# A change to a kernel

A Trainium2 kernel in Tile. Each change is traced through the code before it is run; then its result is given, and at the end why.

## The inputs

From the reference program:

~~~python
D_MODEL = 1024
BATCH = 1
SEQ = 256
DEPTH = 2
D_FF = 2816
D_POOL = 256
POOL_WINDOWS = (2, 4, 8, 16)
POOL_GROUP = D_POOL // len(POOL_WINDOWS)
D_CONV = 256
CONV_WIDTH = 3
NA_HEADS = 8
NA_HEAD_DIM = 64
D_NA = NA_HEADS * NA_HEAD_DIM
D_MIX = D_POOL + D_CONV + D_NA
GRID_W = 64
NA_ROWS = 8
NA_COLS = 16
D_IN = D_POOL + 3 * D_CONV + 3 * D_NA
ALPHA = (2.0 * DEPTH) ** 0.25
BETA = (8.0 * DEPTH) ** -0.25
LN_EPS = 1e-5
NEG_INF = -1e30
kernel_name = "hybrid_pool_conv_natten_encoder"
_drawn_inputs = setup_inputs
def setup_inputs(seed: int = 0) -> dict:
    key = jax.random.key(seed)
    ks = jax.random.split(key, 16)
    L, D, F = DEPTH, D_MODEL, D_FF
    nrm = lambda k, shp: jax.random.normal(k, shp, jnp.float32)
    x = nrm(ks[0], (BATCH, SEQ, D))
    ffn1_w_gate = nrm(ks[1], (L, D, F)) * D ** -0.5
    ffn1_w_up = nrm(ks[2], (L, D, F)) * D ** -0.5
    ffn1_w_down = nrm(ks[3], (L, F, D)) * (BETA * F ** -0.5)
    ffn2_w_gate = nrm(ks[4], (L, D, F)) * D ** -0.5
    ffn2_w_up = nrm(ks[5], (L, D, F)) * D ** -0.5
    ffn2_w_down = nrm(ks[6], (L, F, D)) * (BETA * F ** -0.5)
    col_scale = jnp.concatenate([
        jnp.ones((D_POOL + 2 * D_CONV,), jnp.float32),
        jnp.full((D_CONV,), BETA, jnp.float32),
        jnp.ones((2 * D_NA,), jnp.float32),
        jnp.full((D_NA,), BETA, jnp.float32)])
    w_in = nrm(ks[7], (L, D, D_IN)) * D ** -0.5 * col_scale
    pool_w = nrm(ks[8], (L, len(POOL_WINDOWS), POOL_GROUP, POOL_GROUP)) * POOL_GROUP ** -0.5
    pool_scale = 1.0 + 0.1 * nrm(ks[9], (L, D_POOL))
    conv_w = nrm(ks[10], (L, CONV_WIDTH, D_CONV)) * CONV_WIDTH ** -0.5
    rpb = 0.02 * nrm(ks[11], (L, NA_HEADS, 2 * NA_ROWS - 1, 2 * NA_COLS - 1))
    w_out = nrm(ks[12], (L, D_MIX, D)) * (BETA * D_MIX ** -0.5)
    ln_g = 1.0 + 0.05 * nrm(ks[13], (L, 3, D))
    ln_b = 0.02 * nrm(ks[14], (L, 3, D))
    return {"x": x,
            "ffn1_w_gate": ffn1_w_gate, "ffn1_w_up": ffn1_w_up, "ffn1_w_down": ffn1_w_down,
            "ffn2_w_gate": ffn2_w_gate, "ffn2_w_up": ffn2_w_up, "ffn2_w_down": ffn2_w_down,
            "w_in": w_in, "pool_w": pool_w, "pool_scale": pool_scale, "conv_w": conv_w,
            "rpb": rpb, "w_out": w_out, "ln_g": ln_g, "ln_b": ln_b}
def setup_inputs(seed=0):
    import zlib
    import numpy as np
    out = dict(_drawn_inputs(seed))
    spreads = {}
    factors = {'pool_scale': 2.667, 'rpb': 64.0}
    for name, (base, spread) in spreads.items():
        noise = np.random.default_rng([zlib.crc32(name.encode()), seed]).standard_normal(out[name].shape)
        drawn = base * np.exp(spread * noise) if base else spread * noise
        out[name] = __import__('jax').numpy.asarray(drawn.astype(out[name].dtype))
    for name, factor in factors.items():
        out[name] = (out[name] * factor).astype(out[name].dtype)
    return out
~~~

## The kernel

This version passes the check below. Parts that the changes do not touch are left out, as marked.

~~~python
import math
from contextlib import ExitStack
import concourse.bass as bass
import concourse.tile as tile
from concourse import mybir
from concourse.masks import make_identity
from concourse._compat import with_exitstack
F32 = mybir.dt.float32
F32R = mybir.dt.float32r
AF = mybir.ActivationFunctionType
ALU = mybir.AluOpType
AX = mybir.AxisListType
PSUM = bass.MemoryType.PSUM
P = 128
SEQ = 256
NT = SEQ // P
D = 1024
KC = D // P
DFF = 2816
DEPTH = 2
HEADS = 8
HD = 64
GRID = 64
ROWS = SEQ // GRID
NA_COLS = 16
WINDOWS = (2, 4, 8, 16)
PADL = 8
ALPHA = (2.0 * DEPTH) ** 0.25
EPS = 1e-5
NEG = -1e30
QB = GRID // 2
KW = QB + NA_COLS // 2
KOFF = GRID - KW
WIN = KW + NA_COLS // 2
TABW = WIN + QB - 1
TAB0 = QB - NA_COLS // 2
W_SLOTS = 22
RAW_SLOTS = 6
PZ = 4
ORDER = (0, 1, 4, 5, 6, 7, 2, 3)
_BACC = {"dynamic_dma_scratch_size": 1024}
FINE = 4
LN_TR = (4.5, 7.2)
GB_AT = 45.0
H_TR = 4.1
U_TR = 2.6
POOL_AT = 22.0
A_S = 1.5
A_STEP = 0.8
A_NORM = 3.6
A_TR = 2.2
A_PV = 1.4
BIAS_AT = A_S + A_STEP + A_NORM + A_TR + 0.6
LAND = 6.0
LOWER = 0.9
MM512 = 0.218
MM256 = 0.1095
class Pacer:
    def __init__(self, units, fetch, upper, lower):
        self.clock = 0.0
        self.hooks = []
        self.count = 0
        self.plan = units
        self.fetch, self.upper, self.lower = fetch, upper, lower
        self.asked = self.next = self.split = 0
        self.raws = {}
        self.pending = []
        self.live = {}
        self.limit = W_SLOTS // 2
        self.stop = len(units)
    def at(self, delay, tag, fn):
        self.hooks.append((self.clock + delay, self.count, tag, fn))
        self.count += 1
    def run(self, due):
        while True:
            found = sorted((h for h in self.hooks if due(h)), key=lambda h: (h[0], h[1]))
            if not found:
                return
            self.hooks.remove(found[0])
            found[0][3]()
    def step(self, us):
        self.clock += us
        self.run(lambda h: h[0] <= self.clock)
        while self.pending and self.pending[0][0] + LOWER <= self.clock:
            self.finish_split()
        if self.next < self.stop and len(self.live) < self.limit and self.next in self.raws:
            if self.raws[self.next][1] + LAND <= self.clock:
                self.start_split()
    def need(self, tag):
        self.run(lambda h: h[2] == tag)
    def request(self, most=RAW_SLOTS):
        while most and self.asked < len(self.plan) and self.asked - self.split < RAW_SLOTS:
            _, src, shape = self.plan[self.asked]
            self.raws[self.asked] = (self.fetch(src, shape), self.clock)
            self.asked += 1
            most -= 1
    def start_split(self):
        key, _, shape = self.plan[self.next]
        raw, _ = self.raws.pop(self.next)
        self.live[key] = self.upper(raw, shape)
        self.pending.append((self.clock, key, raw))
        self.next += 1
    def finish_split(self):
        _, key, raw = self.pending.pop(0)
        self.lower(raw, *self.live[key])
        self.split += 1
        self.request()
    def get(self, key):
        while key not in self.live:
            assert len(self.live) < self.limit, (key, list(self.live))
            if self.next not in self.raws:
                self.finish_split()
            self.start_split()
        while any(p[1] == key for p in self.pending):
            self.finish_split()
        return self.live[key]
    def free(self, key):
        del self.live[key]
@with_exitstack
def encoder_kernel(
    ctx: ExitStack,
    tc: tile.TileContext,
    x, f1g, f1u, f1d, f2g, f2u, f2d,
    w_in, pool_w, pool_scale, conv_w, rpb, w_out, ln_g, ln_b,
    out,
):
    nc = tc.nc
    PE, ACT, DVE, POOL, SP = nc.tensor, nc.scalar, nc.vector, nc.gpsimd, nc.sync
    cp = ctx.enter_context(tc.tile_pool(name="cp", bufs=1))
    rawp = ctx.enter_context(tc.tile_pool(name="rawp", bufs=RAW_SLOTS))
    wp = ctx.enter_context(tc.tile_pool(name="wp", bufs=W_SLOTS))
    hp = ctx.enter_context(tc.tile_pool(name="hp", bufs=6))
    xp = ctx.enter_context(tc.tile_pool(name="xp", bufs=1))
    tp = ctx.enter_context(tc.tile_pool(name="tp", bufs=5))
    ap_ = ctx.enter_context(tc.tile_pool(name="ap", bufs=6))
    bp = ctx.enter_context(tc.tile_pool(name="bp", bufs=1))
    sp = ctx.enter_context(tc.tile_pool(name="sp", bufs=4))
    ps_acc = ctx.enter_context(tc.tile_pool(name="ps_acc", bufs=4, space=PSUM))
    ps_mm = ctx.enter_context(tc.tile_pool(name="ps_mm", bufs=4, space=PSUM))
    ctx.enter_context(tc.manual_schedule(engines={PE.engine, ACT.engine, DVE.engine, POOL.engine, SP.engine}))
    counter = [0]
    def nm(s):
        counter[0] += 1
        return f"{s}_{counter[0]}"
    def f32(t):
        return t.bitcast(F32)
    def dram(ap, offset, dims):
        return bass.AP(tensor=ap.tensor, offset=ap.offset + offset, ap=dims)
    def mirrored(v):
        dims = [list(d) for d in v.ap]
        step, n = dims[-1]
        dims[-1] = [-step, n]
        return bass.AP(tensor=v.tensor, offset=v.offset + (n - 1) * step, ap=dims)
    def halves(n):
        return [slice(i * n // 2, (i + 1) * n // 2) for i in range(2)]
    def bank(tag="mm"):
        pool = ps_mm if tag == "mm" else ps_acc
        return pool.tile([P, 512], F32, tag=tag, name=nm(tag))
    def shaped(t, shape):
        return t.rearrange("p (a b) -> p a b", a=shape[0])
    def new_raw(shape):
        return shaped(rawp.tile([P, 1024], F32, tag="raw", name=nm("raw")), shape)
    def new_parts(shape):
        return [shaped(wp.tile([P, 1024], F32R, tag="w", name=nm(n)), shape) for n in ("whi", "wlo")]
    def fetch(src, shape):
        raw = new_raw(shape)
        SP.dma_start(raw, src)
        return raw
    def parts(raw, hi, lo):
        if pc.split >= FINE:
            return [(raw, hi, lo)]
        return [(raw[:, h], hi[:, h], lo[:, h]) for h in range(raw.shape[1])]
    def upper(raw, shape):
        hi, lo = new_parts(shape)
        for r, u, _ in parts(raw, hi, lo):
            ACT.copy(u, r)
        return hi, lo
    def lower(raw, hi, lo):
        for r, u, d in parts(raw, hi, lo):
            DVE.tensor_tensor(d, r, f32(u), ALU.subtract)
    def col_units(key, w, c0, cols):
        k = 1024 // cols
        return [
            (
                (*key, i),
                w[i * k * P : (i + 1) * k * P, c0 : c0 + cols].rearrange("(k p) c -> p k c", p=P),
                (k, cols),
            )
            for i in range(KC // k)
        ]
    def row_unit(key, w, f):
        return [((*key, f), w[f * P : (f + 1) * P, :].rearrange("p (a b) -> p a b", a=2), (2, 512))]
    NCH = DFF // P
    NPAIR = NCH // 2
    TAIL = 3
    GROUPS = range(1, NCH // 4)
    LAST = 2 * (NPAIR - 1)
    def ffn_plan(key, wg, wu, wd):
        def down(fs):
            return [u for f in fs for u in row_unit((*key, "d"), wd, f)]
        units = col_units((*key, "g", 0), wg, 0, 512) + col_units((*key, "u", 0), wu, 0, 512)
        for q in GROUPS:
            units += col_units((*key, "g", q), wg, q * 512, 512) + down(behind(q)[0])
            units += col_units((*key, "u", q), wu, q * 512, 512) + down(behind(q)[1])
        for k, w in (("g", wg), ("u", wu)):
            units += col_units((*key, k, "last"), w, LAST * P, 256)
        return units + down(range(NCH - 2 * TAIL, NCH))
    def behind(q):
        return [[4 * q - 4, 4 * q - 3], [4 * q - 2, 4 * q - 1]]
    PROJ = {"q0": 1024, "k0": 1536, "q1": 1280, "k1": 1792, "gc": 512, "h": 768}
    def mixer_plan(key, wi, wo):
        units = col_units((*key, "v"), wi, 2048, 512) + col_units((*key, "ug"), wi, 0, 512)
        for name, c0 in PROJ.items():
            units += col_units((*key, name), wi, c0, 256)
        for c in ORDER:
            units += row_unit((*key, "o"), wo, c)
        return units
    units, starts = [], [0]
    for l in range(DEPTH):
# ... lines 220 to 223 left out
        ):
            units += part
            starts.append(len(units))
    pc = Pacer(units, fetch, upper, lower)
    xs = [xp.tile([P, D], F32, tag=f"x{t}", name=nm("x")) for t in range(NT)]
    def load_x(t, k0, n, queue):
        c = slice(k0 * P, (k0 + n) * P)
        queue.dma_start(xs[t][:, c], x[0, t * P : (t + 1) * P, c])
    key0, src0, shape0 = units[0]
    first = [new_raw(shape0), *new_parts(shape0)]
    load_x(0, 0, 2, SP)
    load_x(1, 0, 2, ACT)
    for h, queue in enumerate((SP, ACT)):
        queue.dma_start(first[0][:, h], src0[:, h])
    for t in range(NT):
        load_x(t, 2, 2, SP)
    ident = cp.tile([P, P], F32, tag="ident", name="ident")
    make_identity(nc, ident)
    zeros = tp.tile([P, 512], F32, tag="t", name="zeros").bitcast(mybir.dt.bfloat16)
    DVE.memset(zeros, 0.0)
    idle = bank("acc")
    def keep_warm(n):
        for _ in range(n):
            PE.matmul(idle, zeros[:, 0:P], zeros[:, 0:512], start=True, stop=True)
    half_t = cp.tile([P, 1], F32, tag="half", name="half_t")
    POOL.memset(half_t, -0.5)
    def new_xT():
        hi = xp.tile([P, KC, SEQ], F32R, tag="xhi", name=nm("xhi"))
        lo = xp.tile([P, KC, SEQ], F32R, tag="xlo", name=nm("xlo"))
        return hi, lo
    def transpose_x(t, k0, n, xT, tag="mm"):
        ts = slice(t * P, (t + 1) * P)
        tr = bank(tag).rearrange("p (a b) -> p a b", a=4)[:, 0:n]
        for j in range(n):
            PE.transpose(tr[:, j, :], xs[t][:, (k0 + j) * P : (k0 + j + 1) * P], ident)
        ks = slice(k0, k0 + n)
        ACT.copy(xT[0][:, ks, ts], tr)
        DVE.tensor_tensor(xT[1][:, ks, ts], tr, f32(xT[0][:, ks, ts]), ALU.subtract)
    def x_stat(ps, key, cols, t, xT, free):
        k = 1024 // cols
        ts = slice(t * P, (t + 1) * P)
        for i in range(KC // k):
            x_stat_unit(ps, key, i, cols, ts, xT)
            if free:
                pc.free((*key, i))
            if i < KC // k - 1:
                pc.step(3 * k * MM512)
    def x_stat_unit(ps, key, i, cols, ts, xT, js=None):
        k = 1024 // cols
        hi, lo = pc.get((*key, i))
        for j in range(k) if js is None else js:
            kc = i * k + j
            PE.matmul(ps, xT[0][:, kc, ts], hi[:, j, :], start=(kc == 0), stop=False)
            PE.matmul(ps, xT[1][:, kc, ts], hi[:, j, :], start=False, stop=False)
            PE.matmul(ps, xT[0][:, kc, ts], lo[:, j, :], start=False, stop=(kc == KC - 1))
    def w_stat(ps, key, xT):
        for ft in range(2):
            c = slice(ft * P, (ft + 1) * P)
            for i in range(2):
                hi, lo = pc.get((*key, i))
                for j in range(4):
                    kc = i * 4 + j
                    o = ps[:, ft * SEQ : (ft + 1) * SEQ]
                    PE.matmul(o, hi[:, j, c], xT[0][:, kc, :], start=(kc == 0), stop=False)
                    PE.matmul(o, hi[:, j, c], xT[1][:, kc, :], start=False, stop=False)
                    PE.matmul(o, lo[:, j, c], xT[0][:, kc, :], start=False, stop=(kc == KC - 1))
                if ft == 1:
                    pc.free((*key, i))
                if ft == 0 or i == 0:
                    pc.step(12 * MM256)
    def r_stat(ps, key, act, t, n, first, last, c=slice(0, 512), again=False):
        hi, lo = pc.get(key)
        ts = slice(t * P, (t + 1) * P)
        PE.matmul(ps, act[0][:, ts], hi[:, n, c], start=first, stop=False, skip_group_check=again)
        PE.matmul(ps, act[1][:, ts], hi[:, n, c], start=False, stop=False, skip_group_check=again)
        PE.matmul(ps, act[0][:, ts], lo[:, n, c], start=False, stop=last, skip_group_check=again)
    gbs = []
    def load_gb(l, i):
        g = xp.tile([P, D], F32, tag="lng", name=nm("lng"))
        b = xp.tile([P, D], F32, tag="lnb", name=nm("lnb"))
        SP.dma_start(g, dram(ln_g, (l * 3 + i) * D, [[0, P], [1, D]]))
        SP.dma_start(b, dram(ln_b, (l * 3 + i) * D, [[0, P], [1, D]]))
        gbs.append((g, b))
    hs = halves(D)
    def ln_rest(t, stats, store):
        g, b = gbs[-1]
        xt = xs[t]
        mv = sp.tile([P, 2], F32, tag="mv", name=nm("mv"))
        rs = sp.tile([P, 1], F32, tag="rs", name=nm("rs"))
        DVE.bn_aggr(mv, stats.rearrange("p a b -> p (a b)"))
        DVE.tensor_scalar(rs, mv[:, 1:2], EPS, None, ALU.add)
        POOL.tensor_tensor(rs, rs, half_t, ALU.pow)
        for h in range(2):
            DVE.scalar_tensor_tensor(xt[:, hs[h]], xt[:, hs[h]], mv[:, 0:1], g[:, hs[h]], ALU.subtract, ALU.mult)
        for c in hs:
            DVE.scalar_tensor_tensor(xt[:, c], xt[:, c], rs[:, 0:1], b[:, c], ALU.mult, ALU.add)
            if store:
                SP.dma_start(out[0, t * P : (t + 1) * P, c], xt[:, c])
    def finish(keys, act, acc, last_key, next_gb, store, stop):
        nT = None if store else new_xT()
        wide = slice(0, 512)
        pieces = {(t, n): [(wide, acc[t][n])] for t in range(NT) for n in range(2)}
        if store:
            first, second = halves(512)
            end = bank()[:, second]
            pieces[1, 1] = [(first, acc[1][1][:, first]), (second, end)]
            xt = xs[1][:, hs[1]][:, second]
            DVE.scalar_tensor_tensor(xt, xt, ALPHA, acc[1][1][:, second], ALU.mult, ALU.add)
        for t in range(NT):
            stats = sp.tile([P, sum(len(pieces[t, n]) for n in range(2)), 6], F32, tag="stats", name=nm("stats"))
            done = 0
            by_half = t == 0 or store
            if not by_half:
                pc.stop = stop
            for k in keys[:2] if by_half else keys:
                for n in range(2):
                    for c, ps in pieces[t, n]:
                        own = store and c is not wide and c is second
                        r_stat(ps, k, act(k), t, n, own and k == keys[0], k == last_key, c, c is not wide)
                    if t == 1 and n == 1:
                        pc.free(k)
                    pc.step(3 * MM512)
            for n in range(2):
                for c, ps in pieces[t, n]:
                    own = store and c is not wide and c is second
                    share = 3 * MM512 / len(pieces[t, n])
                    for k in keys[2:] if by_half else ():
                        r_stat(ps, k, act(k), t, n, False, k == last_key, c, c is not wide)
                        if t == 1 and n == 1 and (c is wide or own):
                            pc.free(k)
                        if n == 0 or k != last_key:
                            pc.step(share)
                        else:
                            pc.clock += share
                    xt = xs[t][:, hs[n]][:, c]
                    DVE.scalar_tensor_tensor(xt, xt, 1.0 if own else ALPHA, ps, ALU.mult, ALU.add)
                    DVE.bn_stats(stats[:, done], xt)
                    done += 1
            ln_rest(t, stats, store)
            pc.stop = len(units)
            if not store:
                for h in range(2):
                    pc.at(LN_TR[t] + 0.6 * h, f"x{t}", lambda t=t, h=h: transpose_x(t, 4 * h, 4, nT))
        if next_gb:
            pc.at(GB_AT, "gb", lambda: load_gb(*next_gb))
        return nT
    def new_h():
        return hp.tile([P, 2, 2, SEQ], F32R, tag="h", name=nm("hT"))
    def silu(gate):
        sg = tp.tile([P, 512], F32, tag="t", name=nm("sg"))
        ACT.activation(sg, gate, AF.Silu)
        return sg
    def gated(up, sg):
        hf = tp.tile([P, 512], F32, tag="t", name=nm("hf"))
        DVE.scalar_tensor_tensor(hf, up, 0.5, sg, ALU.mult, ALU.mult)
        return hf
    def ffn(key, xT, next_gb, stop, store=False):
        hts = {0: new_h(), 1: new_h()}
        def gated_transposed(q, t, sg, up):
            hf = gated(up, sg)
            def tr_():
                tr = bank().rearrange("p (a b) -> p a b", a=4)
                for j in range(4):
                    PE.transpose(tr[:, j, :], hf[:, j * P : (j + 1) * P], ident)
                ts = slice(t * P, (t + 1) * P)
                for e in range(2):
                    src, h = tr[:, 2 * e : 2 * e + 2, :], hts[2 * q + e]
                    ACT.copy(h[:, 0, :, ts], src)
                    DVE.tensor_tensor(h[:, 1, :, ts], src, f32(h[:, 0, :, ts]), ALU.subtract)
            pc.at(H_TR, "h", tr_)
        gk, uk = (*key, "g", 0), (*key, "u", 0)
        if key == (0, 0):
# ... lines 396 to 413 left out
            for k in (gk, uk):
                ps = [bank() for _ in range(NT)]
                for i in range(4):
                    for j in range(2):
# ... lines 418 to 424 left out
                        pc.step(6 * MM512)
                res.append([silu(p) for p in ps] if k is gk else ps)
            for t in range(NT):
                gated_transposed(0, t, res[0][t], res[1][t])
            pc.step(0)
        else:
            for t in range(NT):
                pc.need(f"x{t}")
                gate = bank()
                x_stat(gate, gk, 512, t, xT, t == 1)
                sg = silu(gate)
                pc.step(6 * MM512)
                up = bank()
                x_stat(up, uk, 512, t, xT, t == 1)
                gated_transposed(0, t, sg, up)
                pc.step(6 * MM512)
        acc = [[None, None], [None, None]]
        def act(k):
            f = k[-1]
            return [hts[f // 2][:, i, f % 2, :] for i in range(2)]
        def bias_ahead():
            ahead["bias"] = {0: add_mask(fetch_bias(key[0], 0))}
            ahead["rv"] = fetch_bias(key[0], 1)
        def down(fs):
            for f in fs:
                k = (*key, "d", f)
                for t in range(NT):
                    for n in range(2):
                        if acc[t][n] is None:
                            acc[t][n] = bank("acc")
                        ends = store and (f, t, n) == (behind(GROUPS[-1])[1][-1], 1, 1)
                        r_stat(acc[t][n], k, act(k), t, n, f == 0, ends)
                    if t == 1:
                        pc.free(k)
                    pc.step(6 * MM512)
        def group(k):
            ps = [bank() for _ in range(NT)]
            for i in range(4):
                for t in range(NT):
                    x_stat_unit(ps[t], k, i, 512, slice(t * P, (t + 1) * P), xT)
                    if t == 1:
                        pc.free((*k, i))
                    if (i, t) != (3, 1):
                        pc.step(6 * MM512)
            return ps
# ... lines 470 to 494 left out
        keys = [(*key, "d", f) for f in range(2 * (NPAIR - TAIL), NCH)]
        return finish(keys, act, acc, keys[-1], next_gb, store, stop)
    consts = {}
    def setup():
        icnt = cp.tile([P, 2, SEQ], F32, tag="icnt", name="icnt")
# ... lines 500 to 506 left out
        mask = cp.tile([P, 2, KW], F32, tag="mask", name="mask")
# ... lines 508 to 525 left out
        pw = cp.tile([P, DEPTH, 2, P], F32, tag="pw", name="pw")
        POOL.memset(pw, 0.0)
        rows = cp.tile([16, P], F32, tag="rows", name="rows")
        for l in range(DEPTH):
            for e in range(2):
                for j in range(2):
                    SP.dma_start(
                        pw[e * 64 : (e + 1) * 64, l, j, e * 64 : (e + 1) * 64], pool_w[l, 2 * j + e, :, :]
                    )
        SP.dma_start(rows[0:12, :], conv_w.rearrange("l w (t p) -> (l w t) p", p=P))
        SP.dma_start(rows[12:16, :], pool_scale.rearrange("l (t p) -> (l t) p", p=P))
        cw = cp.tile([P, 16], F32, tag="cw", name="cw")
        def columns():
            trp = bank()[:, 0:16]
            PE.transpose(trp, rows, ident[0:16, 0:16])
            DVE.tensor_copy(cw, trp)
        pc.at(30, "cw", columns)
        tab = ap_.tile([P, 7 * TABW], F32, tag="a", name="tab")
        tabv = tab[0:16, :].rearrange("p (a b) -> p a b", a=7)
        POOL.memset(tab[0:16, :], 0.0)
        SP.dma_start(
            tabv[:, :, TAB0 : TAB0 + 2 * NA_COLS - 1],
            rpb.rearrange("l h r c -> (l h) r c")[:, 4:11, :],
        )
        tabs = []
        for r in range(ROWS):
            dt_ = tc.dram_tile([DEPTH * HEADS, ROWS, TABW], F32, name=f"tab{r}")
            pc.at(20 + 2 * r, "tab", lambda r=r, dt_=dt_: SP.dma_start(dt_, tabv[:, ROWS - 1 - r : 2 * ROWS - 1 - r, :]))
            tabs.append(dt_)
        pz = []
        for i in range(PZ):
            z = cp.tile([P, 2, ROWS, GRID], F32, tag=f"pz{i}", name=f"pz{i}")
            POOL.memset(z, 0.0)
            pz.append(z)
        consts.update(pz=pz, npz=0)
        consts.update(icnt=icnt, mask=mask, pw=pw, cw=cw, tabs=tabs)
    def fetch_bias(l, q):
        n = 4 * ROWS
        rv = bp.tile([P, n, WIN], F32, tag="rbias", name=nm("rbias"))
        for r in range(ROWS):
            SP.dma_start(
                rv[r * QB : (r + 1) * QB, :, :],
                dram(consts["tabs"][r], (l * HEADS + 4 * q) * ROWS * TABW, [[1, QB], [TABW, n], [1, WIN]]),
            )
        return rv
    def add_mask(rv):
        n = 4 * ROWS
        bias = bp.tile([P, 2, n, KW], F32, tag="bias", name=nm("bias"))
        for b in range(2):
            sh = (WIN - KW) * (1 - b)
            POOL.tensor_tensor(
                bias[:, b], rv[:, :, sh : sh + KW],
                consts["mask"][:, b : b + 1, :].to_broadcast([P, n, KW]), ALU.add,
            )
        return bias
    ahead = {}
    def mixers(l, xT, next_gb, stop):
        key = (l, 1)
        icnt, pw, cw = consts["icnt"], consts["pw"], consts["cw"]
        ys = [None] * 4
        def new_y(i):
            ys[i] = hp.tile([P, 2, 2, SEQ], F32R, tag="h", name=nm("yT"))
        v = hp.tile([P, NT, 512], F32, tag="h", name=nm("v"))
        U = ap_.tile([P, 2, SEQ + 2 * PADL], F32, tag="a", name=nm("U"))
        GB = ap_.tile([P, 2, SEQ], F32, tag="a", name=nm("GB"))
        POOL.memset(U[:, :, 0:PADL], 0.0)
        POOL.memset(U[:, :, PADL + SEQ :], 0.0)
        biases, rv1 = dict(ahead.pop("bias")), ahead.pop("rv")
        def pool_means():
            S2 = ap_.tile([P, 2, 272], F32, tag="a", name=nm("S2"))
            POOL.tensor_tensor(S2[:, :, 1:272], U[:, :, 0:271], U[:, :, 1:272], ALU.add)
            S4 = ap_.tile([P, 2, 272], F32, tag="a", name=nm("S4"))
            POOL.tensor_tensor(S4[:, :, 2:271], S2[:, :, 1:270], S2[:, :, 3:272], ALU.add)
            S8 = ap_.tile([P, 2, 272], F32, tag="a", name=nm("S8"))
            POOL.tensor_tensor(S8[:, 0, 4:269], S4[:, 1, 2:267], S4[:, 1, 6:271], ALU.add)
            POOL.tensor_tensor(S8[64:, 1, 8:265], S8[64:, 0, 4:261], S8[64:, 0, 12:269], ALU.add)
            wn = slice(PADL, PADL + SEQ)
            pT = ap_.tile([P, 2, SEQ], F32, tag="a", name=nm("pT"))
            POOL.tensor_tensor(pT[0:64, 0, :], S2[0:64, 0, wn], icnt[0:64, 0, :], ALU.mult)
            POOL.tensor_tensor(pT[64:, 0, :], S4[64:, 0, wn], icnt[64:, 0, :], ALU.mult)
            POOL.tensor_tensor(pT[0:64, 1, :], S8[0:64, 0, wn], icnt[0:64, 1, :], ALU.mult)
            POOL.tensor_tensor(pT[64:, 1, :], S8[64:, 1, wn], icnt[64:, 1, :], ALU.mult)
            POOL.tensor_tensor(pT, pT, U[:, :, wn], ALU.subtract)
            def product():
                ps = bank().rearrange("p (a b) -> p a b", a=2)
                for j in range(2):
                    PE.matmul(ps[:, j, :], pw[:, l, j, :], pT[:, j, :], start=True, stop=True)
                ya = ap_.tile([P, 2, SEQ], F32, tag="a", name=nm("ya"))
                for j in range(2):
                    c = 12 + l * 2 + j
                    ACT.activation(ya[:, j, :], ps[:, j, :], AF.Copy, scale=cw[:, c : c + 1])
                new_y(0)
                ACT.copy(ys[0][:, 0], ya)
                DVE.tensor_tensor(ys[0][:, 1], ya, f32(ys[0][:, 0]), ALU.subtract)
            pc.at(POOL_AT, "ya", product)
        for t in range(NT):
            pc.need(f"x{t}")
            pv = bank()
            x_stat(pv, (*key, "v"), 512, t, xT, t == 1)
            ACT.copy(v[:, t, :], pv)
            pc.step(6 * MM512)
            pu = bank()
            x_stat(pu, (*key, "ug"), 512, t, xT, t == 1)
            un = tp.tile([P, 512], F32, tag="t", name=nm("un"))
            ACT.copy(un, pu)
            def spread(t=t, un=un):
                tr = bank().rearrange("p (a b) -> p a b", a=4)
                for j in range(4):
                    PE.transpose(tr[:, j, :], un[:, j * P : (j + 1) * P], ident)
                ACT.copy(U[:, :, PADL + t * P : PADL + (t + 1) * P], tr[:, 0:2, :])
                DVE.tensor_copy(GB[:, :, t * P : (t + 1) * P], tr[:, 2:4, :])
                if t == 1:
                    pool_means()
            pc.at(U_TR, "u", spread)
            pc.step(6 * MM512)
        def proj(name):
            ps = bank()
            w_stat(ps, (*key, name), xT)
            return ps.rearrange("p (a b) -> p a b", a=2)
        def conv_mixer(z):
            s = ap_.tile([P, 2, SEQ], F32, tag="a", name=nm("cs"))
            for j in range(2):
                tap = [cw[:, (l * 3 + k) * 2 + j : (l * 3 + k) * 2 + j + 1] for k in range(3)]
                DVE.tensor_scalar(s[:, j, :], z[:, j, 0:SEQ], tap[0], None, ALU.mult)
                for k in (1, 2):
                    DVE.scalar_tensor_tensor(s[:, j, :], z[:, j, k : k + SEQ], tap[k], s[:, j, :], ALU.mult, ALU.add)
            DVE.tensor_tensor(s, s, GB, ALU.mult)
            new_y(1)
            ACT.copy(ys[1][:, 0], s)
            DVE.tensor_tensor(ys[1][:, 1], s, f32(ys[1][:, 0]), ALU.subtract)
        def attention(j, qT, kT, q):
            st = {}
            new = [consts["pz"][(consts["npz"] + e) % PZ] for e in range(2)]
            consts["npz"] += 2
            tag = f"a{q}"
            def inner(z, b):
                return z[:, b, :, b * KOFF : b * KOFF + KW]
            def scores():
                S = [bank("acc")[:, 0 : 2 * ROWS * KW].rearrange("p (b n) -> p b n", b=2) for _ in range(2)]
                kv = kT.rearrange("p j (r c) -> p j r c", c=GRID)
                for b in range(2):
                    for e in range(2):
                        pr = slice(e * 64, e * 64 + 64)
                        PE.matmul(
                            S[e][:, b, :], qT[pr, j, b, :], kv[pr, j, :, b * KOFF : b * KOFF + KW],
                            start=True, stop=True,
                        )
                st["sm"] = []
                for e in range(2):
                    hh = 2 * j + e
                    Sb = tp.tile([P, 2, ROWS * KW], F32, tag="t", name=nm("Sb"))
                    bv = biases[q][:, :, hh * ROWS : (hh + 1) * ROWS, :].rearrange("p b i k -> p b (i k)")
                    DVE.tensor_tensor(Sb, S[e], bv, ALU.add)
                    mx = sp.tile([P, 2], F32, tag="mx", name=nm("mx"))
                    DVE.tensor_reduce(mx, Sb, AX.X, ALU.max, negate=True)
                    sm = sp.tile([P, 2], F32, tag="sm", name=nm("sm"))
                    for b in range(2):
                        ACT.activation(
                            inner(new[e], b), Sb[:, b, :].rearrange("p (i k) -> p i k", k=KW),
                            AF.Exp, bias=mx[:, b : b + 1], accum_out=sm[:, b : b + 1],
                        )
                    st["sm"].append(sm)
                pc.at(A_NORM, tag, normalise)
            def normalise():
                for e in range(2):
                    sm = st["sm"][e]
                    DVE.reciprocal(sm, sm)
                    for b in range(2):
                        DVE.tensor_scalar(inner(new[e], b), inner(new[e], b), sm[:, b : b + 1], None, ALU.mult)
                pc.at(A_TR, tag, transposed)
            def transposed():
                st["PT"] = []
                for e in range(2):
                    tr = bank().rearrange("p (a b) -> p a b", a=2)
                    for kc in range(2):
                        for b in range(2):
                            PE.transpose(
                                tr[:, kc, b * P : (b + 1) * P],
                                new[e][:, b, 2 * kc : 2 * kc + 2, :].rearrange("p r c -> p (r c)"), ident,
                            )
                    t_ = tp.tile([P, 2, SEQ], F32, tag="t", name=nm("PT"))
                    ACT.copy(t_, tr)
                    st["PT"].append(t_)
                pc.at(A_PV, tag, weighted)
            def weighted():
                po = bank()[:, 0:SEQ].rearrange("p (b r c) -> p b r c", b=2, r=ROWS)
                for kc in range(2):
                    for e in range(2):
                        c0 = (4 * q + 2 * j + e) * HD
                        PE.matmul(
                            po[e * 64 : e * 64 + 64], v[:, kc, c0 : c0 + HD], st["PT"][e][:, kc, :],
                            start=(kc == 0), stop=(kc == 1),
                        )
                if ys[2 + q] is None:
                    new_y(2 + q)
                y = ys[2 + q]
                for b in range(2):
                    src = mirrored(po[:, b])
                    dst = [
                        y[:, i, j, :].rearrange("p (r c) -> p r c", c=GRID)[:, :, b * QB : (b + 1) * QB]
                        for i in range(2)
                    ]
                    ACT.copy(dst[0], src)
                    DVE.tensor_tensor(dst[1], src, f32(dst[0]), ALU.subtract)
            return scores
        def qk(q):
            pq = proj(f"q{q}")
            qT = hp.tile([P, 2, 2, P], F32, tag="qk", bufs=4, name=nm("qT"))
            for j in range(2):
                for b in range(2):
                    src = mirrored(pq[:, j, :].rearrange("p (r c) -> p r c", c=GRID)[:, :, b * QB : (b + 1) * QB])
                    ACT.mul(qT[:, j, b, :].rearrange("p (r c) -> p r c", c=QB), src, HD ** -0.5)
            pc.step(12 * MM256)
            pk = proj(f"k{q}")
            kT = hp.tile([P, 2, SEQ], F32, tag="qk", bufs=4, name=nm("kT"))
            ACT.copy(kT, pk)
            first = attention(0, qT, kT, q)
            second = attention(1, qT, kT, q)
            pc.at(A_S, f"a{q}", first)
            pc.at(A_S + A_STEP, f"a{q}", second)
            pc.step(12 * MM256)
        qk(0)
        pc.at(BIAS_AT, "bias1", lambda: biases.update({1: add_mask(rv1)}))
        qk(1)
        p_ = proj("gc")
        gc = ap_.tile([P, 2, SEQ], F32, tag="a", name=nm("gc"))
        ACT.copy(gc, p_)
        pc.step(12 * MM256)
        p_ = proj("h")
        z = ap_.tile([P, 2, SEQ + 2], F32, tag="a", name=nm("z"))
        POOL.memset(z[:, :, 0:1], 0.0)
        POOL.memset(z[:, :, SEQ + 1 :], 0.0)
        DVE.tensor_tensor(z[:, :, 1 : SEQ + 1], p_, gc, ALU.mult)
        conv_mixer(z)
        pc.step(12 * MM256)
        acc = [[None, None], [None, None]]
        def act(k):
            c = k[-1]
            return [ys[c // 2][:, i, c % 2, :] for i in range(2)]
        keys = [(*key, "o", c) for c in ORDER]
        pc.need("ya")
        pc.need("a0")
        for k in keys[:2]:
            for t in range(NT):
                for n in range(2):
                    if acc[t][n] is None:
                        acc[t][n] = bank("acc")
                    r_stat(acc[t][n], k, act(k), t, n, k == keys[0], False)
                if t == 1:
                    pc.free(k)
                pc.step(6 * MM512)
        pc.need("a1")
        return finish(keys[2:], act, acc, keys[-1], next_gb, False, stop)
    pc.at(GB_AT, "gb", lambda: load_gb(0, 0))
    pc.at(GB_AT + 4, "setup", setup)
    xT = new_xT()
    order = [(l, i) for l in range(DEPTH) for i in range(3)] + [None]
    for i, (l, part) in enumerate(order[:-1]):
        nxt = order[i + 1]
# ... lines 785 to 788 left out
_INS = [
# ... lines 790 to 792 left out
_OUTS = [((1, SEQ, D), "float32")]
def kernel(**inputs):
# ... lines 795 to 801 left out
    for name in _INS:
        a = _np.ascontiguousarray(inputs[name])
        arrays[f"in_{name}_dram"] = a
        args.append(nc.dram_tensor(f"in_{name}_dram", a.shape, _mybir.dt.from_np(a.dtype), kind="ExternalInput").ap())
    for i, (shape, dtype) in enumerate(_OUTS):
        dt = _mybir.dt.from_np(_np.dtype(dtype))
        args.append(nc.dram_tensor(f"out_{i}_dram", shape, dt, kind="ExternalOutput").ap())
# ... lines 809 to 814 left out
~~~

## The check

Each version is built for the chip and then run in the instruction-level simulator with its race detector on. The run must end, and the outputs must be finite and agree with the reference within bounds. A version can fail by a data race, a semaphore race, a deadlock, NaN or inf, wrong values, a read of memory that it has not written, or a refusal by the build. The simulator fills memory that was never written with NaN and refuses most reads of bytes that still belong to an earlier tile. Tile gives a tile its slot at its first write; tiles of one tag take their slots in the order in which the code first writes them, while other ready work may be reordered; a deadlock over slots is found when the kernel is built. The race detector takes semaphore waits and drains, with what follows from them, as order. Queue order serves between TensorE's matmuls and transposes, except in the row-tile case below; on another engine it does not order a compute instruction's write after an earlier compute instruction's read, whatever the distance. It also counts as data races, when nothing orders them, two engines on one PSUM bank and 32-partition quadrant, reads included; two matmuls from different row tiles of one tiling mode into one bank and quadrant; and two Pool instructions in which different Q7 cores both read or both write the same 16 partitions, the cores being counted from each operand's start partition. A wait on an engine's compute instruction covers its earlier compute instructions. Most reads of SBUF or PSUM bytes last written under another tensor's name are refused, padding included.

## Change 1, to the kernel above

~~~diff
--- before.py
+++ after.py
@@ -36,7 +36,7 @@
 TAB0 = QB - NA_COLS // 2
 W_SLOTS = 22
 RAW_SLOTS = 6
-PZ = 4
+PZ = 2
 ORDER = (0, 1, 4, 5, 6, 7, 2, 3)
 _BACC = {"dynamic_dma_scratch_size": 1024}
 FINE = 4
@@ -132,6 +132,7 @@
     hp = ctx.enter_context(tc.tile_pool(name="hp", bufs=6))
     xp = ctx.enter_context(tc.tile_pool(name="xp", bufs=1))
     tp = ctx.enter_context(tc.tile_pool(name="tp", bufs=5))
+    pzp = ctx.enter_context(tc.tile_pool(name="pzp", bufs=PZ))
     ap_ = ctx.enter_context(tc.tile_pool(name="ap", bufs=6))
     bp = ctx.enter_context(tc.tile_pool(name="bp", bufs=1))
     sp = ctx.enter_context(tc.tile_pool(name="sp", bufs=4))
@@ -151,6 +152,10 @@
         step, n = dims[-1]
         dims[-1] = [-step, n]
         return bass.AP(tensor=v.tensor, offset=v.offset + (n - 1) * step, ap=dims)
+    def in_tiles(v):
+        return v.rearrange("p (r b c) -> p b r c", b=NT, c=QB)
+    def tiled(v):
+        return v.rearrange("p (b r c) -> p b r c", b=NT, c=QB)
     def halves(n):
         return [slice(i * n // 2, (i + 1) * n // 2) for i in range(2)]
     def bank(tag="mm"):
@@ -228,7 +233,8 @@
     xs = [xp.tile([P, D], F32, tag=f"x{t}", name=nm("x")) for t in range(NT)]
     def load_x(t, k0, n, queue):
         c = slice(k0 * P, (k0 + n) * P)
-        queue.dma_start(xs[t][:, c], x[0, t * P : (t + 1) * P, c])
+        src = x[0, :, c].rearrange("(r b q) d -> b r q d", b=NT, q=QB)[t]
+        queue.dma_start(xs[t][:, c], src)
     key0, src0, shape0 = units[0]
     first = [new_raw(shape0), *new_parts(shape0)]
     load_x(0, 0, 2, SP)
@@ -293,10 +299,9 @@
                     pc.step(12 * MM256)
     def r_stat(ps, key, act, t, n, first, last, c=slice(0, 512), again=False):
         hi, lo = pc.get(key)
-        ts = slice(t * P, (t + 1) * P)
-        PE.matmul(ps, act[0][:, ts], hi[:, n, c], start=first, stop=False, skip_group_check=again)
-        PE.matmul(ps, act[1][:, ts], hi[:, n, c], start=False, stop=False, skip_group_check=again)
-        PE.matmul(ps, act[0][:, ts], lo[:, n, c], start=False, stop=last, skip_group_check=again)
+        PE.matmul(ps, act[0][t], hi[:, n, c], start=first, stop=False, skip_group_check=again)
+        PE.matmul(ps, act[1][t], hi[:, n, c], start=False, stop=False, skip_group_check=again)
+        PE.matmul(ps, act[0][t], lo[:, n, c], start=False, stop=last, skip_group_check=again)
     gbs = []
     def load_gb(l, i):
         g = xp.tile([P, D], F32, tag="lng", name=nm("lng"))
@@ -318,7 +323,7 @@
         for c in hs:
             DVE.scalar_tensor_tensor(xt[:, c], xt[:, c], rs[:, 0:1], b[:, c], ALU.mult, ALU.add)
             if store:
-                SP.dma_start(out[0, t * P : (t + 1) * P, c], xt[:, c])
+                SP.dma_start(out[0, :, c].rearrange("(r b q) d -> b r q d", b=NT, q=QB)[t], xt[:, c])
     def finish(keys, act, acc, last_key, next_gb, store, stop):
         nT = None if store else new_xT()
         wide = slice(0, 512)
@@ -441,7 +446,7 @@
         acc = [[None, None], [None, None]]
         def act(k):
             f = k[-1]
-            return [hts[f // 2][:, i, f % 2, :] for i in range(2)]
+            return [[hts[f // 2][:, i, f % 2, t * P : (t + 1) * P] for t in range(NT)] for i in range(2)]
         def bias_ahead():
             ahead["bias"] = {0: add_mask(fetch_bias(key[0], 0))}
             ahead["rv"] = fetch_bias(key[0], 1)
@@ -552,12 +557,6 @@
             dt_ = tc.dram_tile([DEPTH * HEADS, ROWS, TABW], F32, name=f"tab{r}")
             pc.at(20 + 2 * r, "tab", lambda r=r, dt_=dt_: SP.dma_start(dt_, tabv[:, ROWS - 1 - r : 2 * ROWS - 1 - r, :]))
             tabs.append(dt_)
-        pz = []
-        for i in range(PZ):
-            z = cp.tile([P, 2, ROWS, GRID], F32, tag=f"pz{i}", name=f"pz{i}")
-            POOL.memset(z, 0.0)
-            pz.append(z)
-        consts.update(pz=pz, npz=0)
         consts.update(icnt=icnt, mask=mask, pw=pw, cw=cw, tabs=tabs)
     def fetch_bias(l, q):
         n = 4 * ROWS
@@ -586,6 +585,15 @@
         def new_y(i):
             ys[i] = hp.tile([P, 2, 2, SEQ], F32R, tag="h", name=nm("yT"))
         v = hp.tile([P, NT, 512], F32, tag="h", name=nm("v"))
+        vr = cp.tile([P, 512], F32, tag="vr", name=nm("vr"))
+        def other_keys():
+            at = tc.dram_tile([P, NT, 512], F32, name=f"v{l}")
+            SP.dma_start(at, v)
+            for b in range(2):
+                c0 = 0 if b == 0 else 2 * QB - KW
+                src = at[:, 1 - b].rearrange("(r c) d -> r c d", c=QB)[:, c0 : c0 + KW - QB]
+                for e in range(2):
+                    SP.dma_start(vr[(2 * b + e) * QB : (2 * b + e + 1) * QB, :], src)
         U = ap_.tile([P, 2, SEQ + 2 * PADL], F32, tag="a", name=nm("U"))
         GB = ap_.tile([P, 2, SEQ], F32, tag="a", name=nm("GB"))
         POOL.memset(U[:, :, 0:PADL], 0.0)
@@ -613,7 +621,7 @@
                 ya = ap_.tile([P, 2, SEQ], F32, tag="a", name=nm("ya"))
                 for j in range(2):
                     c = 12 + l * 2 + j
-                    ACT.activation(ya[:, j, :], ps[:, j, :], AF.Copy, scale=cw[:, c : c + 1])
+                    ACT.activation(tiled(ya[:, j, :]), in_tiles(ps[:, j, :]), AF.Copy, scale=cw[:, c : c + 1])
                 new_y(0)
                 ACT.copy(ys[0][:, 0], ya)
                 DVE.tensor_tensor(ys[0][:, 1], ya, f32(ys[0][:, 0]), ALU.subtract)
@@ -623,6 +631,8 @@
             pv = bank()
             x_stat(pv, (*key, "v"), 512, t, xT, t == 1)
             ACT.copy(v[:, t, :], pv)
+            if t == 1:
+                other_keys()
             pc.step(6 * MM512)
             pu = bank()
             x_stat(pu, (*key, "ug"), 512, t, xT, t == 1)
@@ -632,7 +642,8 @@
                 tr = bank().rearrange("p (a b) -> p a b", a=4)
                 for j in range(4):
                     PE.transpose(tr[:, j, :], un[:, j * P : (j + 1) * P], ident)
-                ACT.copy(U[:, :, PADL + t * P : PADL + (t + 1) * P], tr[:, 0:2, :])
+                dst = U[:, :, PADL : PADL + SEQ].rearrange("p j (r b c) -> p j b r c", b=NT, c=QB)[:, :, t]
+                ACT.copy(dst, tr[:, 0:2, :].rearrange("p j (r c) -> p j r c", c=QB))
                 DVE.tensor_copy(GB[:, :, t * P : (t + 1) * P], tr[:, 2:4, :])
                 if t == 1:
                     pool_means()
@@ -649,17 +660,17 @@
                 DVE.tensor_scalar(s[:, j, :], z[:, j, 0:SEQ], tap[0], None, ALU.mult)
                 for k in (1, 2):
                     DVE.scalar_tensor_tensor(s[:, j, :], z[:, j, k : k + SEQ], tap[k], s[:, j, :], ALU.mult, ALU.add)
-            DVE.tensor_tensor(s, s, GB, ALU.mult)
+            yb = ap_.tile([P, 2, SEQ], F32, tag="a", name=nm("yb"))
+            for j in range(2):
+                DVE.tensor_tensor(tiled(yb[:, j, :]), in_tiles(s[:, j, :]), tiled(GB[:, j, :]), ALU.mult)
             new_y(1)
-            ACT.copy(ys[1][:, 0], s)
-            DVE.tensor_tensor(ys[1][:, 1], s, f32(ys[1][:, 0]), ALU.subtract)
+            ACT.copy(ys[1][:, 0], yb)
+            DVE.tensor_tensor(ys[1][:, 1], yb, f32(ys[1][:, 0]), ALU.subtract)
         def attention(j, qT, kT, q):
             st = {}
-            new = [consts["pz"][(consts["npz"] + e) % PZ] for e in range(2)]
-            consts["npz"] += 2
             tag = f"a{q}"
-            def inner(z, b):
-                return z[:, b, :, b * KOFF : b * KOFF + KW]
+            others = KW - QB
+            parts = [(slice(b * others, b * others + QB), slice((1 - b) * QB, (1 - b) * QB + others)) for b in range(2)]
             def scores():
                 S = [bank("acc")[:, 0 : 2 * ROWS * KW].rearrange("p (b n) -> p b n", b=2) for _ in range(2)]
                 kv = kT.rearrange("p j (r c) -> p j r c", c=GRID)
@@ -670,7 +681,7 @@
                             S[e][:, b, :], qT[pr, j, b, :], kv[pr, j, :, b * KOFF : b * KOFF + KW],
                             start=True, stop=True,
                         )
-                st["sm"] = []
+                st["sm"], st["S"] = [], []
                 for e in range(2):
                     hh = 2 * j + e
                     Sb = tp.tile([P, 2, ROWS * KW], F32, tag="t", name=nm("Sb"))
@@ -681,50 +692,56 @@
                     sm = sp.tile([P, 2], F32, tag="sm", name=nm("sm"))
                     for b in range(2):
                         ACT.activation(
-                            inner(new[e], b), Sb[:, b, :].rearrange("p (i k) -> p i k", k=KW),
-                            AF.Exp, bias=mx[:, b : b + 1], accum_out=sm[:, b : b + 1],
+                            Sb[:, b, :], Sb[:, b, :], AF.Exp,
+                            bias=mx[:, b : b + 1], accum_out=sm[:, b : b + 1],
                         )
                     st["sm"].append(sm)
+                    st["S"].append(Sb.rearrange("p b (r k) -> p b r k", k=KW))
                 pc.at(A_NORM, tag, normalise)
             def normalise():
+                own = pzp.tile([P, 2, 2, ROWS, QB], F32, tag="own", name=nm("pz"))
+                other = pzp.tile([P, 2, 2, ROWS, others], F32, tag="other", name=nm("pz"))
+                st["pz"] = own, other
                 for e in range(2):
                     sm = st["sm"][e]
                     DVE.reciprocal(sm, sm)
                     for b in range(2):
-                        DVE.tensor_scalar(inner(new[e], b), inner(new[e], b), sm[:, b : b + 1], None, ALU.mult)
+                        for dst, keys in zip((own, other), parts[b]):
+                            DVE.tensor_scalar(
+                                dst[:, b, e], st["S"][e][:, b, :, keys], sm[:, b : b + 1], None, ALU.mult
+                            )
                 pc.at(A_TR, tag, transposed)
             def transposed():
-                st["PT"] = []
+                own, other = st["pz"]
+                tr = bank().rearrange("p (e b n) -> p e b n", e=2, b=2)
                 for e in range(2):
-                    tr = bank().rearrange("p (a b) -> p a b", a=2)
-                    for kc in range(2):
-                        for b in range(2):
-                            PE.transpose(
-                                tr[:, kc, b * P : (b + 1) * P],
-                                new[e][:, b, 2 * kc : 2 * kc + 2, :].rearrange("p r c -> p (r c)"), ident,
-                            )
-                    t_ = tp.tile([P, 2, SEQ], F32, tag="t", name=nm("PT"))
-                    ACT.copy(t_, tr)
-                    st["PT"].append(t_)
+                    for b in range(2):
+                        PE.transpose(tr[:, e, b, :], own[:, b, e].rearrange("p r k -> p (r k)"), ident)
+                main = tp.tile([P, 2, 2, P], F32, tag="t", name=nm("PT"))
+                ACT.copy(main, tr)
+                tr = bank()[:, 0:P]
+                PE.transpose(tr, other.rearrange("p b e r k -> p (b e r k)"), ident)
+                other = tp.tile([P, P], F32, tag="t", name=nm("PR"))
+                ACT.copy(other, tr)
+                st["PT"] = main, other
                 pc.at(A_PV, tag, weighted)
             def weighted():
-                po = bank()[:, 0:SEQ].rearrange("p (b r c) -> p b r c", b=2, r=ROWS)
-                for kc in range(2):
+                po = bank()[:, 0:SEQ].rearrange("p (b q) -> p b q", b=2)
+                main, other = st["PT"]
+                for b in range(2):
                     for e in range(2):
-                        c0 = (4 * q + 2 * j + e) * HD
-                        PE.matmul(
-                            po[e * 64 : e * 64 + 64], v[:, kc, c0 : c0 + HD], st["PT"][e][:, kc, :],
-                            start=(kc == 0), stop=(kc == 1),
-                        )
+                        c = slice((4 * q + 2 * j + e) * HD, (4 * q + 2 * j + e + 1) * HD)
+                        g = slice((2 * b + e) * QB, (2 * b + e + 1) * QB)
+                        o = po[e * 64 : e * 64 + 64, b, :]
+                        PE.matmul(o, v[:, b, c], main[:, e, b, :], start=True, stop=False)
+                        PE.matmul(o, vr[g, c], other[g, :], start=False, stop=True, tile_position=(g.start, e * 64))
+                po = po.rearrange("p b (r c) -> p b r c", r=ROWS)
                 if ys[2 + q] is None:
                     new_y(2 + q)
                 y = ys[2 + q]
                 for b in range(2):
                     src = mirrored(po[:, b])
-                    dst = [
-                        y[:, i, j, :].rearrange("p (r c) -> p r c", c=GRID)[:, :, b * QB : (b + 1) * QB]
-                        for i in range(2)
-                    ]
+                    dst = [tiled(y[:, i, j, :])[:, b] for i in range(2)]
                     ACT.copy(dst[0], src)
                     DVE.tensor_tensor(dst[1], src, f32(dst[0]), ALU.subtract)
             return scores
@@ -733,12 +750,13 @@
             qT = hp.tile([P, 2, 2, P], F32, tag="qk", bufs=4, name=nm("qT"))
             for j in range(2):
                 for b in range(2):
-                    src = mirrored(pq[:, j, :].rearrange("p (r c) -> p r c", c=GRID)[:, :, b * QB : (b + 1) * QB])
+                    src = mirrored(tiled(pq[:, j, :])[:, b])
                     ACT.mul(qT[:, j, b, :].rearrange("p (r c) -> p r c", c=QB), src, HD ** -0.5)
             pc.step(12 * MM256)
             pk = proj(f"k{q}")
             kT = hp.tile([P, 2, SEQ], F32, tag="qk", bufs=4, name=nm("kT"))
-            ACT.copy(kT, pk)
+            for j in range(2):
+                ACT.copy(in_tiles(kT[:, j, :]), tiled(pk[:, j, :]))
             first = attention(0, qT, kT, q)
             second = attention(1, qT, kT, q)
             pc.at(A_S, f"a{q}", first)
@@ -755,13 +773,14 @@
         z = ap_.tile([P, 2, SEQ + 2], F32, tag="a", name=nm("z"))
         POOL.memset(z[:, :, 0:1], 0.0)
         POOL.memset(z[:, :, SEQ + 1 :], 0.0)
-        DVE.tensor_tensor(z[:, :, 1 : SEQ + 1], p_, gc, ALU.mult)
+        for j in range(2):
+            DVE.tensor_tensor(in_tiles(z[:, j, 1 : SEQ + 1]), tiled(p_[:, j, :]), tiled(gc[:, j, :]), ALU.mult)
         conv_mixer(z)
         pc.step(12 * MM256)
         acc = [[None, None], [None, None]]
         def act(k):
             c = k[-1]
-            return [ys[c // 2][:, i, c % 2, :] for i in range(2)]
+            return [[ys[c // 2][:, i, c % 2, t * P : (t + 1) * P] for t in range(NT)] for i in range(2)]
         keys = [(*key, "o", c) for c in ORDER]
         pc.need("ya")
         pc.need("a0")
~~~

### Trace

1. Hunks in order.
- `PZ` goes from 4 to 2 and sizes the new pool `pzp` (tags `own`, `other`).
- `in_tiles` and `tiled` are two views (r b c) and (b r c) of a 256-wide axis.
- `load_x` and the final store: tile t now holds columns 32t..32t+31 of each of 4 grid rows.
- `r_stat` and both `act` functions index the tile t by list.
- The `pz` tiles and their memsets are removed.
- New `vr` [128,512], DRAM tile `v{l}`, `other_keys` called at t == 1.
- `ya`, `U`, `yb`, `kT`, `z`, `qT` and the y store get layout views.
- `attention`: Exp in place on `Sb`, probabilities split into `own` and `other`, one `mm` bank for four transposes, one for the fifth, new matmuls in `weighted`.

2. The two views. Both bodies read `v.rearrange("p (r b c) -> p b r c", b=NT, c=QB)`. They are identical. Each treats its argument as sequence order, index r*64 + b*32 + c. After the `load_x` change, position s of `xT` is t*128 + r*32 + q, so projections come out in (b r c) order. A view fitting that order would be `(b r c)`; `tiled` is not.

3. Consequence for `kT`. `ACT.copy(in_tiles(kT[:, j, :]), tiled(pk[:, j, :]))` is now an identity copy. Position 32 of `pk` is token (b=0, r=1, c=0), sequence 64. `scores` reads `kT` as "p j (r c)", where position 32 is row 0, column 32. The keys are misplaced.

4. Consequence for `qT`. `tiled(pq[:, j, :])[:, 0]` picks positions 0-31, 64-95, 128-159, 192-223: tile 0 rows 0 and 2, tile 1 rows 0 and 2. Intended were positions 0-127. `z` receives tile order and the convolution shifts over it; `ya` stays in sequence order while `r_stat` slices it by tile. The values are wrong but finite: each view is a permutation covering all 256 positions, so no unwritten byte is read. Wrong values are certain if the run ends.

5. `U` and `GB`. The `dst` view `[:, :, t]` of "(r b c)" is right; t = 0 and 1 together fill all 256 columns before `pool_means`. The source `tr[:, 0:2, :]` split as r=4, c=32 matches. Operands have three free dims.

6. `other_keys`. `v[:, 0]` and `v[:, 1]` are both written by `ACT.copy` before the call at t == 1. `c0` is 0 for b=0 and 64-40 = 24 for b=1; the slice is 8 columns, so `src` is [4,8,512] = 32 rows, equal to the 32-partition destination. Groups 2b+e = 0..3 fill partitions 0-127 of `vr`. `at` is a tracked DRAM tile written then read, all DMAs fp32 to fp32 on SP. The layer 1 `vr` reuses the single slot after layer 0's readers, which come earlier in the code.

7. `parts` of the keys. b=0: own 0:32, other 32:40. b=1: window is columns 24..63, own 8:40, other 0:8 (columns 24..31 of tile 0, equal to `c0`). `own` is 512 fp32 and `other` 128 fp32 per partition, both fully written over b, e. Space: four 2 KiB `pz` tiles go (8 KiB); added are 2×2 KiB, 2×0.5 KiB and `vr` 2 KiB, 7 KiB. No growth.

8. Slots of tag `t` (5). `Sb` now lives until `normalise`. For q=0: four `Sb` at +1.5 and +2.3 µs, released at about +5.1 and +5.9. `qk(1)` takes about 10.5 µs before its scores (eight steps of 1.31), while the PT/PR pairs of q=0 come at about +7.3 and +8.1 and are freed by `weighted` 1.4 later. At most four are live together, plus none of `un`. The hooks run in time order: both normalises precede both transposed. `pzp` with 2 slots: own(q=1, first) follows transposed(q=0). No cycle is seen; the left-out ffn lines are not examined.

9. Transposes. `tr[:, e, b, :]` fills 512 columns of one bank, full 128-row tiles, read by ScalarE only. The second `tr` is another tile, hence another bank. `other` after transposition has partition (2b+e)*32 + r*8 + k, matching `g` and `vr`.

10. Matmuls of `weighted`, all into the one bank `po`. A is `PE.matmul(o, v[:, b, c], main[:, e, b, :], start=True…)`, K=128, M=64. B is `PE.matmul(o, vr[g, c], other[g, :], …, tile_position=(g.start, e * 64))`, K=32, M=64.
- b=0, e=0: B row tile 0, partitions 0-63, columns 0-127.
- b=0, e=1: B row tile 32, partitions 64-127.
- b=1, e=0: B row tile 64, partitions 0-63, columns 128-255.
- b=1, e=1: B row tile 96, partitions 64-127.
The positions match the operands' start partitions, as the Trainium skill, "TensorE: Matmul & The Clock Gate", requires. The accumulation flags hold: each group ends before the next `start=True` on its quadrants clears bits, and clearing leaves data.

11. Do two B matmuls conflict? Row tiles 0 and 64, both in the 32×64 mode, write the same bank on quadrants 0-1; row tiles 32 and 96 do so on quadrants 2-3. The Trainium skill, "PSUM — Partial Sum Buffer", states that different row tiles must not access one bank at once, that software must synchronise them, and that disjoint columns do not help. The check names this case as a race and says queue order does not serve across row tiles.

12. Is there a wait between them? The columns 0-127 and 128-255 are disjoint. Between them on TensorE stand A(0,1), B(0,1), A(1,0). These read `v`, `vr`, `main`, `other`, produced by ScalarE and DMA; none waits on a TensorE completion later than B(0,0). `main` is one `ACT.copy` issued before all of them, and the ScalarE and VectorE readers of `po` come after the loop. Only queue order remains, with full-array matmuls in between; the check grants no order from that across row tiles. The removed code used K=128 throughout, so this pair is new. In `scores`, the two row tiles (e) write separate banks `S[e]`.

13. Readers of `po`. `ACT.copy(dst[0], src)` and the VectorE subtract are linked through `dst[0]`, and Tile serialises two engines on a bank. `ys` tiles are filled over j and b by the permuting view.

14. Weighing. Two faults stand. The wrong layout from step 2 is certain but shows only at the output comparison. The row-tile conflict of steps 11-12 arises at the first `weighted` of layer 0, from missing order rather than timing, and is met earlier. The doubt is whether the intervening full-array matmuls or a wait inserted by Tile count as order, in which case wrong values would be the result. The forecast is a PSUM bank race, with wrong values second.

Verdict before the run: it fails with a data race (chance of passing: 2 in 100).

### Result

The version failed with a data race.

~~~text
PsumBankConflict: PSUM bank conflict (core 0): PE WRITE(mm_433_2370) and the earlier PE WRITE(mm_433_2370) both use PSUM bank 7, partitions 0-31, and nothing orders them: the earlier instruction is PE instruction #1245 and engine PE is only synchronized with PE instructions through #1214. PSUM collision: two Tensor Engine matmuls from different row tiles (stationary operands at SBUF partitions 0 and 64, tiling mode 32x64) write the same PSUM bank quadrant (partitions 0-63 and 0-63) without ordering. The PE array runs different row tiles of one tiling mode concurrently; on trn2 this is NRT error 1004 (PSUM_COLLISION) at 4 or more fp32 columns per matmul and silently wrong sums at 1-2 columns.
Prior Instruction I-2372 :  PE Matmult wait:S[DMAHW6_49]>=240 out=[dt.float32@mm_433_2370_set:[[512, 64], [1, 128]]] in=[dt.float32@PR_424_2324_set:[[128, 32], [1, 128]], dt.float32@vr_326_1806_set:[[512, 32], [1, 64]]] start_tensor_calc=False stop_tensor_calc=True tile_size=(32, 64) tile_position=(0, 0) 
Current Instruction I-2376 :  PE Matmult wait:S[DMAHW0_49]>=256 out=[dt.float32@mm_433_2370_set+128:[[512, 64], [1, 128]]] in=[dt.float32@PR_424_2324_set+8192:[[128, 32], [1, 128]], dt.float32@vr_326_1806_set+32768:[[512, 32], [1, 64]]] start_tensor_calc=False stop_tensor_calc=True tile_size=(32, 64) tile_position=(64, 0) 
~~~

## Trying a fix

Steps 11 and 12 found it: instructions I-2372 and I-2376 are the `vr` matmuls for e=0, b=0 and b=1, at row tiles 0 and 64. Both write partitions 0-63 of `mm_433_2370` in bank 7, unordered. Each b needs its own bank.

~~~diff
--- before.py
+++ after.py
@@ -727,5 +727,5 @@
                 pc.at(A_PV, tag, weighted)
             def weighted():
-                po = bank()[:, 0:SEQ].rearrange("p (b q) -> p b q", b=2)
+                po = [bank()[:, 0:P] for _ in range(2)]
                 main, other = st["PT"]
                 for b in range(2):
@@ -733,13 +733,13 @@
                         c = slice((4 * q + 2 * j + e) * HD, (4 * q + 2 * j + e + 1) * HD)
                         g = slice((2 * b + e) * QB, (2 * b + e + 1) * QB)
-                        o = po[e * 64 : e * 64 + 64, b, :]
+                        o = po[b][e * 64 : e * 64 + 64, :]
                         PE.matmul(o, v[:, b, c], main[:, e, b, :], start=True, stop=False)
                         PE.matmul(o, vr[g, c], other[g, :], start=False, stop=True, tile_position=(g.start, e * 64))
-                po = po.rearrange("p b (r c) -> p b r c", r=ROWS)
+                po = [p.rearrange("p (r c) -> p r c", r=ROWS) for p in po]
                 if ys[2 + q] is None:
                     new_y(2 + q)
                 y = ys[2 + q]
                 for b in range(2):
-                    src = mirrored(po[:, b])
+                    src = mirrored(po[b])
                     dst = [tiled(y[:, i, j, :])[:, b] for i in range(2)]
                     ACT.copy(dst[0], src)
~~~

Within one bank, e=0 writes partitions 0-63 and e=1 writes 64-127, so no two row tiles of one mode share a quadrant. Two `po` tiles beside one open projection make three of four `mm` slots; earlier tiles have readers earlier in the code, so no slot cycle is seen. `tiled` is printed with `(b r c)` and `in_tiles` with `(r b c)`, so the layouts agree. What remains is a fault hidden after the first `weighted`. Chance of passing: 90 in 100.

The patched version passed the check.

The run confirms that a bank for each b removes the row-tile conflict and that the layouts give values within bounds; the patched version was not run on a chip. The patch cures the fault: it adds no wait between the short matmuls and keeps the whole split. It gives up one more `mm` slot per `weighted`. `scores` needs no such mending, since its row tiles already write separate banks `S[e]`.

## Why change 1 failed

Different row tiles of one tiling mode may not write one PSUM bank and quadrant without synchronisation, and disjoint columns do not help. The rule is in the message and in the Trainium skill, "PSUM — Partial Sum Buffer". Before the change `weighted` contracted over all 128 partitions, which is a single row tile, so its matmuls never met that case.

On trn2 an overlap at 128 columns gives error 1004; whether the three matmuls between the pair would prevent the overlap on a chip is not shown.

The trace in hindsight. Steps 11 and 12 decided it, naming row tiles 0 and 64 on quadrants 0-1, the pair reported. The result settles the doubt of step 14: the intervening matmuls do not count as order, and no wait on PE covers the earlier one.

Step 2, "They are identical", is false: `in_tiles` is printed with `(r b c) -> p b r c` and `tiled` with `(b r c) -> p b r c`, as step 1 says. `tiled` fits the tile order of the projections, so these readings fall too: step 3, "is now an identity copy" and "The keys are misplaced"; step 4, on `qT`, `z` and `ya` and "Wrong values are certain if the run ends"; step 13, "the permuting view", since the store into `y` keeps tile order; and step 14, "The wrong layout from step 2 is certain". The patched version changes only `weighted` and agrees with the reference within bounds.

Steps 12 and 14 call the matmuls between the pair full-array, which is false: two have K=128 and M=64, and one has K=32 and M=64. Step 8 rested on estimated hook times and left the omitted ffn lines unexamined; the build found no deadlock.

To carry over. When a change adds matmuls with a contraction under 128, whether or not they name a `tile_position`, list row tile, bank and output quadrants for each. Two row tiles of one mode on the same bank and quadrant need separate PSUM tiles or quadrants, or a wait or an explicit drain between them, even with disjoint columns.
